# A change to a kernel

A Trainium2 kernel in raw Bass for eight cores. Each change is traced through the code before it is run; then its result is given, and at the end why.

## The inputs

From the reference program:

~~~python
D_MODEL = 1024
BATCH = 8
SEQ = 2048
DEPTH = 1
HEAD_DIM = 64
ATTN_HEADS = 8
DILATION_GROUPS = ((128, 1), (512, 4), (2048, 16))
N_GROUPS = len(DILATION_GROUPS)
ATTN_WIDTH = ATTN_HEADS * HEAD_DIM
QKV_WIDTH = N_GROUPS * ATTN_WIDTH
BLOCK = 128
ROPE_THETA = 10000.0
NEG_INF = -1e30
SSM_GROUP = 16
SSM_GROUPS = 32
SSM_WIDTH = SSM_GROUP * SSM_GROUPS
SSM_STATE = 64
DT_MIN = 1e-3
DT_MAX = 1e-1
N_BRANCH = 2
IN_WIDTH = 3 * QKV_WIDTH + SSM_WIDTH + N_BRANCH * D_MODEL
D_FF = -(-(8 * D_MODEL) // (3 * 256)) * 256
DN_ALPHA = (2.0 * DEPTH) ** 0.25
DN_BETA = (8.0 * DEPTH) ** -0.25
LN_EPS = 1e-5
def setup_inputs(seed: int = 0) -> dict:
    key = jax.random.key(seed)
    ks = jax.random.split(key, 24)
    f32 = jnp.float32
    L = DEPTH
    def nrm(k, shape, scale):
        return jax.random.normal(k, shape, f32) * scale
    x = jax.random.normal(ks[0], (BATCH, SEQ, D_MODEL), f32)
    w_in = nrm(ks[1], (L, D_MODEL, IN_WIDTH), D_MODEL ** -0.5)
    b_gate = nrm(ks[2], (L, N_BRANCH, D_MODEL), 0.02)
    w_attn_br = nrm(ks[3], (L, ATTN_WIDTH, D_MODEL), ATTN_WIDTH ** -0.5)
    w_ssm_br = nrm(ks[4], (L, SSM_WIDTH, D_MODEL), SSM_WIDTH ** -0.5)
    w_out = nrm(ks[5], (L, D_MODEL, D_MODEL), DN_BETA * D_MODEL ** -0.5)
    ssm_a_re = -0.5 + nrm(ks[6], (L, SSM_GROUPS, SSM_STATE), 0.01)
    ssm_a_im = (math.pi * jnp.arange(SSM_STATE, dtype=f32))[None, None, :] + nrm(ks[7], (L, SSM_GROUPS, SSM_STATE), 0.01)
    ssm_log_dt = jax.random.uniform(ks[8], (L, SSM_GROUPS), f32, math.log(DT_MIN), math.log(DT_MAX))
    ssm_b_re = nrm(ks[9], (L, SSM_GROUPS, SSM_STATE, SSM_GROUP), (2 * SSM_GROUP) ** -0.5)
    ssm_b_im = nrm(ks[10], (L, SSM_GROUPS, SSM_STATE, SSM_GROUP), (2 * SSM_GROUP) ** -0.5)
    ssm_c_re = nrm(ks[11], (L, SSM_GROUPS, SSM_GROUP, SSM_STATE), SSM_STATE ** -0.5)
    ssm_c_im = nrm(ks[12], (L, SSM_GROUPS, SSM_GROUP, SSM_STATE), SSM_STATE ** -0.5)
    ssm_d = nrm(ks[13], (L, SSM_WIDTH), 1.0)
    w_glu = nrm(ks[14], (L, SSM_WIDTH, 2 * SSM_WIDTH), SSM_WIDTH ** -0.5)
    ln1_g = 1.0 + nrm(ks[15], (L, D_MODEL), 0.02)
    ln1_b = nrm(ks[16], (L, D_MODEL), 0.02)
    w_ff_gate = nrm(ks[17], (L, D_MODEL, D_FF), D_MODEL ** -0.5)
    w_ff_up = nrm(ks[18], (L, D_MODEL, D_FF), D_MODEL ** -0.5)
    w_ff_down = nrm(ks[19], (L, D_FF, D_MODEL), DN_BETA * D_FF ** -0.5)
    ln2_g = 1.0 + nrm(ks[20], (L, D_MODEL), 0.02)
    ln2_b = nrm(ks[21], (L, D_MODEL), 0.02)
    return {"x": x, "w_in": w_in, "b_gate": b_gate, "w_attn_br": w_attn_br,
            "w_ssm_br": w_ssm_br, "w_out": w_out, "ssm_a_re": ssm_a_re,
            "ssm_a_im": ssm_a_im, "ssm_log_dt": ssm_log_dt, "ssm_b_re": ssm_b_re,
            "ssm_b_im": ssm_b_im, "ssm_c_re": ssm_c_re, "ssm_c_im": ssm_c_im,
            "ssm_d": ssm_d, "w_glu": w_glu, "ln1_g": ln1_g, "ln1_b": ln1_b,
            "w_ff_gate": w_ff_gate, "w_ff_up": w_ff_up, "w_ff_down": w_ff_down,
            "ln2_g": ln2_g, "ln2_b": ln2_b}
~~~

## The kernel

This version passes the check below. Parts that the changes do not touch are left out, as marked.

~~~python
import math
from contextlib import ExitStack
import numpy as np
import concourse.bass as bass
import concourse.mybir as mybir
from concourse.bass_utils import run_bass_kernel_spmd
F32 = mybir.dt.float32
BF16 = mybir.dt.bfloat16
I32 = mybir.dt.int32
AF = mybir.ActivationFunctionType
ALU = mybir.AluOpType
S_LEN = 2048
D = 1024
# ... lines 14 to 23 left out
def _consts():
    c = {}
    c["ident"] = np.eye(128, dtype=np.float32)
    half = 32
# ... lines 28 to 38 left out
def build_program():
    nc = bass.Bass("TRN2", target_bir_lowering=False)
    def din(name, shape, dt=F32):
        return nc.dram_tensor(name, list(shape), dt, kind="ExternalInput").ap()
# ... lines 43 to 59 left out
    w_fd_d = din("w_ff_down", [128, 22, D])
    out_d = nc.dram_tensor("out", [S_LEN, D], F32, kind="ExternalOutput").ap()
    hscr = nc.dram_tensor("hscr", [S_LEN, D], F32, kind="Internal").ap()
    mscr = nc.dram_tensor("mscr", [4, 128, 5, 2048], BF16, kind="Internal").ap()
    escr = nc.dram_tensor("escr", [4, 128, 2, 1024], F32, kind="Internal").ap()
    gtb = nc.dram_tensor("gtb", [8, 128, NKT, 2, 128], BF16, kind="Internal").ap()
    ffb = nc.dram_tensor("ffb", [11, 128, NKT, 2, 256], BF16, kind="Internal").ap()
    brb = nc.dram_tensor("brb", [128, 20, 1024], BF16, kind="Internal").ap()
    fdb = nc.dram_tensor("fdb", [128, 22, D], BF16, kind="Internal").ap()
    kscr = nc.dram_tensor("kscr", [32, 16, KROW], BF16, kind="Internal").ap()
    def at(name, word, shape, dt):
        return nc.alloc_sbuf_tensor_at(name, list(shape), dt, offset=SBUF0 + 4 * word)
    class Arena:
        def __init__(self, word):
            self.word = word
        def take(self, name, shape, dt):
            n = 1
            for v in shape[1:]:
                n *= v
            t = at(name, self.word, shape, dt)
            self.word += n // 2 if dt == BF16 else n
            assert SBUF0 + 4 * self.word <= 229368, name
            return t
    fixed = Arena(0)
    xT = fixed.take("xT", [128, NKT, S_LEN], BF16)
    ident = fixed.take("ident", [128, 128], BF16)
# ... lines 86 to 89 left out
    A0 = fixed.word
# ... lines 91 to 94 left out
    YgT = at("YgT", A0 + 4096, [128, 4, 4, 512], BF16)
    ar = Arena(A0 + 4096)
# ... lines 97 to 109 left out
    ECB = [at("ECB%d" % i, A0 + 2048 * i, [128, 2, 1024], F32) for i in range(2)]
# ... lines 111 to 114 left out
    W1B = [at("W1B%d" % i, A0 + 12288 + 1024 * i, [128, 2048], BF16) for i in range(2)]
    WDB = [at("WDB%d" % i, A0 + 14336 + 1024 * i, [128, 2048], BF16) for i in range(2)]
    GX = at("GX", A0 + 16384, [128, 2048], F32)
    GX2 = at("GX2", A0 + 29696, [128, 2048], F32)
    PEX, PTU, PKI = (at(nm, A0 + 16384 + 544 * i, [128, 32, 17], F32) for i, nm in enumerate(("PEX", "PTU", "PKI")))
# ... lines 120 to 125 left out
    ULB = [at("ULB%d" % i, A0 + 2048 + 512 * i, [128, 1024], BF16) for i in range(4)]
    KSB = at("KSB", A0 + 31744, [128, 4, 2, KROW], BF16)
    ar = Arena(A0 + 41984)
    X2 = ar.take("X2", [128, 32, 16], F32)
# ... lines 130 to 169 stand in the diff
    PSALL = es.enter_context(nc.psum_tensor("ps", [128, 8, 512], F32))
    PS = [PSALL[:, i, :] for i in range(8)]
    def sem(name):
        return es.enter_context(nc.semaphore(name))
    def sems(name, n):
        return [sem("%s%d" % (name, i)) for i in range(n)]
    d_ident, d_ssmc, d_rope = sem("d_ident"), sem("d_ssmc"), sem("d_rope")
    d_xin = sems("d_xin", 8)
    d_wqkv = sems("d_wqkv", 2)
    d_wu, d_wv0 = sem("d_wu"), sem("d_wv0")
# ... lines 180 to 187 stand in the diff
    d_xj, d_hs, d_out, d_hj = sems("d_xj", 2), sems("d_hs", 4), sems("d_out", 2), sems("d_hj", 2)
    p_xt, a_xev = sem("p_xt"), sem("a_xev")
    g_vones = sem("g_vones")
    p_proj, v_rmul, v_q, g_q = sem("p_proj"), sem("v_rmul"), sem("v_q"), sem("g_q")
    p_v, a_vev = sem("p_v"), sem("a_vev")
    p_qk, a_exp, g_sel, p_pv, v_acc = sem("p_qk"), sem("a_exp"), sem("g_sel"), sem("p_pv"), sem("v_acc")
    a_nln, a_nexp, v_norm = sem("a_nln"), sem("a_nexp"), sem("v_norm")
    v_gen, a_gen = sem("v_gen"), sem("a_gen")
    p_u, a_uev, p_ul, a_ul = sem("p_u"), sem("a_uev"), sem("p_ul"), sem("a_ul")
# ... lines 197 to 203 stand in the diff
    p_wo, v_res, v_st, a_sq, v_nb, a_ln, v_lg, g_lb = (sem("p_wo"), sem("v_res"), sem("v_st"), sem("a_sq"),
                                                       sem("v_nb"), sem("a_ln"), sem("v_lg"), sem("g_lb"))
    a_hb, p_ht, v_ht = sem("a_hb"), sem("p_ht"), sem("v_ht")
    p_ff, a_sg, v_at, p_dn = sem("p_ff"), sem("a_sg"), sem("v_at"), sem("p_dn")
# ... lines 208 to 214 left out
    for it in range(6):
        for blk in range(16):
            count += len(key_blocks(it, blk))
# ... lines 218 to 223 stand in the diff
    def chunks(t, n):
        return t.rearrange("p (k c) -> p k c", k=n)
    V = {}
    def dve_program(e):
# ... lines 228 to 234 left out
        for it in range(6):
            for bi in range(16):
# ... lines 237 to 243 left out
                if it == 3:
                    for m in NORM_MUL.get(bi, ()):
                        norm_mul(e, 0, m)
                if it == 0 and bi == 0:
# ... lines 248 to 255 stand in the diff
        c, half = divmod(u, 2)
        n = it * 8 + c
        qk, tc = divmod(c, 4)
        ps = PS[2 * (c % 2) + half if it == 0 else 6 + half]
        csl = slice(tc * 512, (tc + 1) * 512)
        cs, sn = cosT[:, csl], sinT[:, csl]
        e.wait_ge(p_proj, 2 * n + half + 1)
        if half == 0:
            if n:
                e.wait_ge(v_q, n)
            e.tensor_tensor(out=RA[:], in0=ps, in1=cs, op=ALU.mult).then_inc(v_rmul, 1)
            if n >= 2:
                e.wait_ge(g_q, n - 1)
# ... lines 269 to 295 left out
        if (it, bi) in PHASE_STEPS:
# ... lines 297 to 303 left out
    def norm_mul(e, hq, m):
        if hq == 0 and m == 0:
            for i in range(2):
                e.wait_ge(d_es[i], 32)
        tc, pr = divmod(m, 2)
        csl = slice(tc * 512, (tc + 1) * 512)
        e.wait_ge(a_nexp, 8 * hq + m + 1)
        for i in range(2):
            e.tensor_tensor(out=attnT[64 * i:64 * i + 64, tc, 2 * hq + pr, :], in0=ACC[0:64, 2 * pr + i, csl],
                            in1=ZT[0:64, i, :], op=ALU.mult).then_inc(v_norm, 1)
    k = [0]
    def mark(ins):
        k[0] += 1
        return ins.then_inc(v_gen, 1)
# ... lines 318 to 320 left out
    def tt(e, out, in0, in1, op):
        own(e)
        mark(e.tensor_tensor(out=out, in0=in0, in1=in1, op=op))
    def ts(e, out, in0, s1, op0):
        own(e)
        mark(e.tensor_scalar(out=out, in0=in0, scalar1=s1, scalar2=None, op0=op0))
    def cp(e, out, in_):
        own(e)
        mark(e.tensor_copy(out=out, in_=in_))
    def magnitude(e, out, in_):
        own(e)
        mark(e.scalar_tensor_tensor(out=out, in0=in_, scalar=-1.0, in1=in_, op0=ALU.mult, op1=ALU.max))
# ... lines 333 to 345 left out
    def dve_prepare(e):
# ... lines 347 to 371 left out
        mark(e.reciprocal(out=sc(iDEN), in_=sc(iDEN)))
# ... lines 373 to 410 left out
        for q in range(4):
# ... lines 412 to 423 left out
            V["xr", q] = k[0]
# ... lines 425 to 427 left out
    def phases(e, q, step):
        ec = ECB[q % 2]
        if step == 0:
            if q >= 2:
                e.wait_ge(d_es[q % 2], 16)
            tt(e, ec[:, 1, :].rearrange("p (g c) -> p g c", g=8),
               CIDX.rearrange("p (o c) -> p o c", o=1).to_broadcast([128, 8, 128]),
               over_cols(TH16[:, 8 * q:8 * q + 8], 128), ALU.mult)
        elif step == 1:
            cp(e, ec[:, 0, :].bitcast(I32), ec[:, 1, :])
        elif step == 2:
            cp(e, ec[:, 0, :], ec[:, 0, :].bitcast(I32))
        else:
# ... lines 441 to 491 stand in the diff
            j = 4 * c + i
            for nh in range(2):
                hsl = slice(nh * 512, (nh + 1) * 512)
# ... lines 495 to 500 left out
                e.scalar_tensor_tensor(out=HT1[i][:, hsl], in0=XJ[j % 2][:, hsl], scalar=ALPHA, in1=PS[6 + nh],
# ... lines 502 to 505 left out
            for nh in range(2):
                e.bn_stats(out=STC[:, i, 6 * nh:6 * nh + 6], in_=HT1[i][:, nh * 512:(nh + 1) * 512]).then_inc(v_st, 1)
# ... lines 508 to 609 left out
    def pe_program(e):
# ... lines 611 to 616 left out
        for it in range(6):
            for bi in range(16):
# ... lines 619 to 622 left out
                    projection(e, it + 1, todo[1:])
                else:
# ... lines 625 to 632 stand in the diff
        for u in us:
            if u < 16:
# ... lines 635 to 637 left out
    def qk_proj(e, it, u):
        c, half = divmod(u, 2)
# ... lines 640 to 643 left out
        if it == 0:
            bank = 2 * (c % 2) + half
            if c >= 2:
                e.wait_ge(v_rmul, 4 * (n - 2) + 2 + 2 * half)
        else:
            bank = 6 + half
# ... lines 650 to 703 left out
    def pe_prepare(e):
        def transpose_x(j):
# ... lines 706 to 708 left out
            pst = PS[6 + j % 2].bitcast(BF16)
# ... lines 710 to 712 left out
        def input_map(q):
            e.wait_ge(v_gen, V["ls", q])
            for hb in range(2):
                if q:
                    e.wait_ge(a_w1, 2 * (q - 1) + hb + 1)
                pst = PS[2 + hb].bitcast(BF16)
                for i in range(8):
                    g8, mh = divmod(8 * hb + i, 2)
# ... lines 721 to 733 left out
        def chunk_inputs(q):
            e.wait_ge(a_uev, 16)
            for hb in range(2):
                n = 2 * q + hb
                e.wait_ge(*((a_xev, 16) if n < 2 else (a_ul, n - 1)))
                pst = PS[6 + hb].bitcast(BF16)
                for i in range(8):
                    g8, mh = divmod(8 * hb + i, 2)
# ... lines 742 to 769 left out
        for q in range(3):
            chunk_inputs(q)
# ... lines 772 to 836 stand in the diff
                    if f >= 2:
                        e.wait_ge(v_ys if which == 0 else a_glu, n - 1)
                    elif tc:
                        e.wait_ge(v_ma if which == 0 else v_ms, tc * 8 - 1 + f)
                    col = (f + 4 * which) * 128
                    for kt in range(4):
                        ins = e.matmul(PS[2 * (f % 2) + which], lhsT=Wglu[:, kt, col:col + 128], rhs=YgT[:, tc, kt, :],
                                       start=(kt == 0), stop=(kt == 3))
                    ins.then_inc(p_glu, 1)
            for dt in range(8):
                n = tc * 8 + dt
                if n < 8:
                    e.wait_ge(d_wgf[n % NWG], 16 * (n // NWG + 1))
                else:
                    e.wait_ge(d_wg[n % NWG], 16 * (n // NWG - (1 if n % NWG < 2 else 0)))
                for br in range(2):
# ... lines 853 to 856 left out
                    for kt in range(NKT):
                        ins = e.matmul(PS[4 + br], lhsT=WG[n % NWG][:, kt, br, :], rhs=xT[:, kt, csl],
                                       start=(kt == 0), stop=(kt == NKT - 1))
                    ins.then_inc(p_gate, 1)
                if dt < 2:
                    e.wait_ge(v_ys, tc * 4 + 3 + dt)
# ... lines 863 to 869 stand in the diff
                ins.then_inc(p_ba, 1)
                e.wait_ge(*((v_ys, tc * 4 + 4) if dt < 2 else (v_ms, n - 1)))
                for kt in range(4):
                    ins = e.matmul(PS[1 + 2 * (n % 2)], lhsT=Wsb[:, kt, dt * 128:(dt + 1) * 128],
# ... lines 874 to 884 left out
    def mix_proj(e, c):
        if c == 0:
            e.wait_ge(d_wo, 16)
# ... lines 888 to 897 left out
    def h_transpose(e, c):
        for j in range(4 * c, 4 * c + 4):
# ... lines 900 to 904 left out
            pst = PS[4 + j % 2].bitcast(BF16)
# ... lines 906 to 944 left out
    def act_program(e):
        act_prepare(e)
        for it in range(6):
            for bi in range(16):
# ... lines 949 to 951 left out
                        if u >= 16:
                            values_out(e, it + 1, u - 16)
# ... lines 954 to 959 stand in the diff
                    e.wait_ge(v_gen, V["turn", q])
# ... lines 961 to 969 stand in the diff
        n = 16 * it + bi
        nk = len(key_blocks(it, bi))
        e.wait_ge(p_qk, n + 1)
        if n >= 2:
            e.wait_ge(p_pv, n - 1)
        e.activation(out=PB[bi % 2][:, :, 0:nk, :],
                     in_=PSALL[:, 0:4, 0:nk * 128].rearrange("p h (k q) -> p h k q", k=nk),
                     func=AF.Exp, scale=0.125).then_inc(a_exp, 1)
    def norm_exp(e, hq, m):
        tc, pr = divmod(m, 2)
        n = 8 * hq + m
        e.wait_ge(v_acc, 48 * (hq + 1))
        if n:
            e.wait_ge(a_nexp, n)
        e.activation(out=ZT[64:128, :, :], in_=ACC[64:128, 2 * pr:2 * pr + 2, tc * 512:(tc + 1) * 512],
                     func=AF.Ln).then_inc(a_nln, 1)
        e.wait_ge(a_nln, n + 1)
        if n:
            e.wait_ge(v_norm, 2 * n)
        e.activation(out=ZT[0:64, :, :], in_=ZT[64:128, :, :], func=AF.Exp, scale=-1.0).then_inc(a_nexp, 1)
# ... lines 990 to 994 left out
    def act_prepare(e):
# ... lines 996 to 1047 left out
        for s_ in range(16):
# ... lines 1049 to 1052 left out
            e.activation(out=U_sb[:, :, 15 - s_, :], in_=PS[s_ % 2].rearrange("p (g h) -> p g h", g=32),
                         func=AF.Copy).then_inc(a_uev, 1)
        for q in range(3):
            chunk_out(q)
# ... lines 1057 to 1074 stand in the diff
    def ln_norm(e, c, i):
        e.wait_ge(v_nb, 2 * c + 2)
        e.activation(out=HT1[i][:], in_=HT1[i][:], func=AF.Identity, scale=STC[:, i, 15:16],
                     bias=STC[:, i, 16:17]).then_inc(a_ln, 1)
    def ln_cast(e, c, i):
# ... lines 1080 to 1082 left out
        e.activation(out=HB[i][:], in_=HT1[i][:], func=AF.Copy).then_inc(a_hb, 1)
    def act_mix(e):
        for tc in range(4):
            for f in range(4):
# ... lines 1087 to 1090 left out
                elif tc:
# ... lines 1092 to 1133 left out
    def pool_program(e):
# ... lines 1135 to 1139 left out
        def load_qkv(it):
# ... lines 1141 to 1143 left out
            if it >= 2:
                e.wait_ge(p_v, 8 * (it - 1))
# ... lines 1146 to 1149 left out
        def copies(it):
            if it == 0:
                e.wait_ge(d_ks, 16 * 16)
                for lo, src in ((0, w_glu_d), (4, w_ab_d), (8, w_sb_d)):
                    e.dma_start(out=brb[:, lo:lo + 4, :], in_=src).then_inc(d_cb, 16)
            if it == 1:
# ... lines 1156 to 1164 stand in the diff
        for j in range(4, 8):
            load_x(j)
# ... lines 1167 to 1180 left out
        for it in range(6):
            for bi in range(16):
                mask(e, it, bi)
                if it < 5:
                    for u in units(bi):
                        if u < 16 and u % 2:
                            rope_add(e, it + 1, u // 2)
# ... lines 1188 to 1194 stand in the diff
        n = it * 8 + c
        qk, tc = divmod(c, 4)
        e.wait_ge(v_rmul, 4 * n + 4)
        e.tensor_tensor(out=(Qg if qk == 0 else Kg)[it % 2][:, 1, tc * 512:(tc + 1) * 512], in0=RC[n % 2][:],
                        in1=RD[n % 2][:], op=ALU.add).then_inc(g_q, 1)
    def mask(e, it, bi):
        e.wait_ge(a_exp, 16 * it + bi + 1)
        for ki, kb in enumerate(key_blocks(it, bi)):
# ... lines 1203 to 1206 left out
    def load_x_rows(e, j):
        if j >= 2:
            e.wait_ge(v_res, 2 * (j - 1))
        e.dma_start(out=XJ[j % 2][:], in_=x_tiles[j]).then_inc(d_xj[j % 2], 16)
    def ln_shift(e, c, i):
        j = 4 * c + i
        e.wait_ge(v_lg, j + 1)
        e.tensor_tensor(out=HT1[i][:], in0=HT1[i][:], in1=LN1[:, 1, :], op=ALU.add).then_inc(g_lb, 1)
# ... lines 1215 to 1225 stand in the diff
            e.dma_start(out=WG[n % NWG][:], in_=w_gate_d[n]).then_inc(d_wgf[n % NWG], 16)
        for n in range(6):
            load_wg(n)
        for tc in range(4):
            for dt in range(8):
                n = tc * 8 + dt
                e.wait_ge(v_ms, n + 1)
                if tc >= 2 and dt == 0:
                    e.wait_ge(p_wo, 8 * (tc - 1))
                e.tensor_tensor(out=MX[tc % 2][:, dt, :], in0=TM[n % 2][0][:], in1=TM[n % 2][1][:],
                                op=ALU.add).then_inc(g_mx, 1)
# ... lines 1237 to 1252 left out
    def pool_ffn(e):
        for j in range(16):
            e.wait_ge(v_lg, 17 + j)
            e.tensor_tensor(out=PRE[j % 2][:], in0=PRE[j % 2][:], in1=LN2[:, 1, :], op=ALU.add).then_inc(g_lb, 1)
            e.wait_ge(g_lb, 17 + j)
            e.dma_start(out=o_tiles[j], in_=PRE[j % 2][:]).then_inc(d_out[j % 2], 16)
    def sp_program(e):
# ... lines 1260 to 1264 left out
        e.wait_ge(v_gen, V["ls", 1])
        e.dma_start(out=cosT[:], in_=cos_d).then_inc(d_rope, 16)
# ... lines 1267 to 1280 stand in the diff
        store_chunk(1)
        store_chunk(2)
        store_maps(3)
        store_chunk(3)
        for q in range(4):
            e.wait_ge(v_gen, V["tap", q])
# ... lines 1287 to 1290 left out
        for q in range(4):
            wi = mscr[q, :, 3:5, :].rearrange("p a (g m c) -> p (a g) m c", g=4, m=2)
            for mh in range(2):
                for s_ in range(8):
                    o = (8 * mh + s_) * 16
                    e.dma_start(out=wi[16 * s_:16 * s_ + 16, :, mh, :],
                                in_=kscr[8 * q:8 * q + 8, :, o:o + 256].rearrange("g h c -> h g c")).then_inc(d_kx, 16)
        for q in range(4):
            e.wait_ge(a_ec, 2 * q + 2)
            e.dma_start(out=escr[q], in_=ECB[q % 2][:]).then_inc(d_es[q % 2], 16)
        for i in range(2):
            e.wait_ge(d_w1s[i], 32)
            e.wait_ge(d_wds[i], 32)
            e.wait_ge(d_es[i], 32)
# ... lines 1305 to 1326 stand in the diff
            e.wait_ge(d_wgf[n % NWG], 16 * (n // NWG + 1))
            e.dma_start(out=gtb[n], in_=WG[n % NWG][:]).then_inc(d_gs[n % NWG], 16)
        def load_wg(n):
            e.wait_ge(p_gate, 2 * (n - NWG) + 2)
            if n < 16:
                e.wait_ge(d_gs[(n - 8) % NWG], 16 * ((n - 8) // NWG + 1))
                if n < 14:
                    e.wait_ge(d_gs[n % NWG], 16 * ((n - NWG) // NWG + 1))
            e.dma_start(out=WG[n % NWG][:], in_=gtb[n % 8]).then_inc(d_wg[n % NWG], 16)
# ... lines 1336 to 1339 left out
        def load_h_rows(j):
            e.wait_ge(v_res, 32 + 2 * (j - 1) if j >= 2 else 32)
            e.wait_ge(d_hs[j % 4], 16 * (j // 4 + 1))
            e.dma_start(out=XJ[j % 2][:], in_=hscr[j * 128:(j + 1) * 128, :]).then_inc(d_hj[j % 2], 16)
# ... lines 1344 to 1349 stand in the diff
        store_wg(6)
        store_wg(7)
        for n in range(8, 32):
            load_wg(n)
            if n == 24:
                e.wait_ge(d_cf, 176)
                e.wait_ge(p_ba, 16)
                load_wf(0)
# ... lines 1358 to 1368 stand in the diff
        e.wait_ge(v_ms, 32)
        e.wait_ge(g_mx, 32)
        e.dma_start(out=Wdn[:, 0:14, :], in_=fdb[:, 0:14, :]).then_inc(d_wdn, 16)
        loaded = 7
        for qt in range(4):
# ... lines 1374 to 1376 left out
            for kk in range(qt * 11, qt * 11 + 11):
# ... lines 1378 to 1380 left out
                if kk == 4:
                    e.wait_ge(p_wo, 32)
                    e.dma_start(out=Wdn[:, 14:22, :], in_=fdb[:, 14:22, :]).then_inc(d_wdn, 16)
# ... lines 1384 to 1440 left out
    for it in range(6):
# ... lines 1442 to 1468 left out
~~~

## The check

Each version is built for the chip and then run in the instruction-level simulator with its race detector on. The run must end, and the outputs must be finite and agree with the reference within bounds. A version can fail by a data race, a semaphore race, a deadlock, NaN or inf, wrong values, a read of memory that it has not written, or a refusal by the build. The simulator fills memory that was never written with NaN and refuses most reads of bytes that still belong to an earlier tile.

## Change 1, to the kernel above

~~~diff
--- before.py
+++ after.py
@@ -130,40 +130,41 @@
     Y1 = ar.take("Y1", [128, 32, 16], F32)
     Y2 = ar.take("Y2", [128, 32, 16], F32)
     PR = ar.take("PR", [128, 32, 17], F32)
-    MQ = [at("MQ%d" % i, A0 + o, [128, 5, 2048], BF16) for i, o in enumerate((16384, 23552))]
-    WI = [MQ[i][:, 3:5, :].rearrange("p a (g m c) -> p (a g) m c", g=4, m=2) for i in range(2)]
-    EQ = [at("EQ%d" % i, A0 + o, [128, 2, 1024], F32) for i, o in enumerate((21504, 33792))]
-    Ytok = at("Ytok", A0 + 28672, [128, 16, 128], BF16)
-    ar = Arena(A0 + 29696)
-    BM1 = ar.take("BM1", [128, 1024], F32)
-    BM2 = ar.take("BM2", [128, 1024], F32)
-    BSW = ar.take("BSW", [128, 1024], F32)
-    BGS = ar.take("BGS", [128, 1024], F32)
-    HP = at("HP", A0 + 35840, [128, 8, 128], BF16)
+    EQ = [at("EQ%d" % i, A0 + o, [128, 2, 1024], F32) for i, o in enumerate((19456, 33792))]
+    SCA = [at("SCA%d" % i, A0 + o, [128, 2, 2048], BF16) for i, o in enumerate((21504, 35840))]
+    SCB = [at("SCB%d" % i, A0 + o, [128, 3, 2048], BF16) for i, o in enumerate((23552, 26624))]
+    WI = [SCB[i][:, 1:3, :].rearrange("p a (g m c) -> p (a g) m c", g=4, m=2) for i in range(2)]
+    ar = Arena(A0 + 16384)
+    BM1 = ar.take("BM1", [128, 512], F32)
+    BM2 = ar.take("BM2", [128, 512], F32)
+    BGS = ar.take("BGS", [128, 512], F32)
+    HP = ar.take("HP", [128, 8, 128], BF16)
+    Ytok = ar.take("Ytok", [128, 16, 128], BF16)
     YS = [at("YS%d" % i, A0 + 16384 + 1024 * i, [128, 4, 512], BF16) for i in range(2)]
-    Wglu = at("Wglu", A0 + 12288, [128, 4, 1024], BF16)
-    Wab = at("Wab", A0 + 14336, [128, 4, 1024], BF16)
-    Wsb = at("Wsb", A0 + 36352, [128, 4, 1024], BF16)
+    Wglu = at("Wglu", A0 + 29696, [128, 4, 1024], BF16)
+    Wab = at("Wab", A0 + 31744, [128, 4, 1024], BF16)
+    Wsb = at("Wsb", A0 + 38400, [128, 4, 1024], BF16)
     Wo = at("Wo", A0 + 40448, [128, 8, 1024], BF16)
     MX = [at("MX%d" % i, A0 + o, [128, 8, 512], BF16) for i, o in enumerate((18432, 22016))]
     WG = [at("WG%d" % i, A0 + o, [128, NKT, 2, 128], BF16)
-          for i, o in enumerate((9216, 10240, 11264, 38400, 39424, 20480))]
+          for i, o in enumerate((20480, 9216, 10240, 11264, 36352, 37376))]
     NWG = 6
     GT = [[at("GT%d%d" % (i, b), A0 + 35328 + 512 * i + 256 * b, [128, 512], BF16) for b in range(2)] for i in range(2)]
-    TM = [[at("TM%d%d" % (i, b), A0 + 33280 + 1024 * i + 512 * b, [128, 512], F32) for b in range(2)] for i in range(2)]
+    TM = [[at("TM%d%d" % (i, b), A0 + (33792 + 1024 * i + 512 * b - 512 if i + b else 29184), [128, 512], F32)
+           for b in range(2)] for i in range(2)]
     LN1 = at("LN1", A0 + 24064, [128, 2, D], F32)
-    HT1 = [at("HT1%d" % i, A0 + 26112 + 1024 * i, [128, D], F32) for i in range(4)]
-    XJ = [at("XJ%d" % i, A0 + 30208 + 1024 * i, [128, D], F32) for i in range(2)]
-    HB = [at("HB%d" % i, A0 + o, [128, D], BF16) for i, o in enumerate((32256, 32768, 8192, 8704))]
+    HT1 = [at("HT1%d" % i, A0 + 12288 + 1024 * i, [128, D], F32) for i in range(4)]
+    XJ = [at("XJ%d" % i, A0 + 26112 + 1024 * i, [128, D], F32) for i in range(2)]
+    HB = [at("HB%d" % i, A0 + o, [128, D], BF16) for i, o in enumerate((28160, 28672, 8192, 8704))]
     DDG = at("DDG", A0 + 44544, [128, 4, 2, 16], F32)
     STC = at("STC", A0 + 44544, [128, 4, 17], F32)
     LN2 = at("LN2", A0 + 24064, [128, 2, D], F32)
     Wdn = at("Wdn", A0 + 33280, [128, 22, D], BF16)
     WF = [at("WF%d" % i, A0 + o, [128, NKT, 2, 256], BF16)
-          for i, o in enumerate((0, 4096, 12288, 6144, 2048, 14336, 10240))]
+          for i, o in enumerate((0, 4096, 6144, 2048, 31232, 10240, 29184))]
     NWS = 7
     AT = at("AT", A0 + 16384, [128, 22, 512], BF16)
-    PRE = [at("PRE%d" % i, A0 + 26112 + 1024 * i, [128, D], F32) for i in range(2)]
+    PRE = [at("PRE%d" % i, A0 + 12288 + 1024 * i, [128, D], F32) for i in range(2)]
     SG = at("SG", A0 + 9216, [128, 512], F32)
     ST = [at("ST%d" % i, A0 + 44616 + 32 * i, [128, 32], F32) for i in range(2)]
     es = ExitStack()
@@ -180,8 +181,8 @@
     d_prm, d_bc, d_ddg = sem("d_prm"), sem("d_bc"), sem("d_ddg")
     d_w1s, d_wds, d_uls, d_ks, d_es = sems("d_w1s", 2), sems("d_wds", 2), sems("d_uls", 4), sem("d_ks"), sems("d_es", 2)
     d_kx = sem("d_kx")
-    d_mq, d_eq = sems("d_mq", 2), sems("d_eq", 2)
-    d_wbr, d_wg, d_wo = sem("d_wbr"), sems("d_wg", NWG), sem("d_wo")
+    d_ma, d_mb, d_eq = sems("d_ma", 2), sems("d_mb", 2), sems("d_eq", 2)
+    d_wgl, d_wbr, d_wg, d_wo = sem("d_wgl"), sem("d_wbr"), sems("d_wg", NWG), sem("d_wo")
     d_wgf, d_gs = sems("d_wgf", NWG), sems("d_gs", NWG)
     d_cf, d_cd, d_cb = sem("d_cf"), sem("d_cd"), sem("d_cb")
     d_ln1, d_ln2, d_wdn, d_wf = sem("d_ln1"), sem("d_ln2"), sem("d_wdn"), sems("d_wf", NWS)
@@ -197,7 +198,8 @@
     g_zero, p_w1, a_w1, p_km, a_km, a_wd = (sem("g_zero"), sem("p_w1"), sem("a_w1"),
                                                     sem("p_km"), sem("a_km"), sem("a_wd"))
     a_ec, g_hp0 = sem("a_ec"), sem("g_hp0")
-    p_bu, a_sw, p_y, a_gel, p_yt = sem("p_bu"), sem("a_sw"), sem("p_y"), sem("a_gel"), sem("p_yt")
+    p_bu, a_sw, p_y, a_gel, p_yt, a_yg = (sem("p_bu"), sem("a_sw"), sem("p_y"), sem("a_gel"), sem("p_yt"),
+                                           sem("a_yg"))
     p_glu, a_glu, v_ys = sem("p_glu"), sem("a_glu"), sem("v_ys")
     p_gate, a_gate, p_ba, p_bs, v_ma, v_ms, g_mx = (sem("p_gate"), sem("a_gate"), sem("p_ba"), sem("p_bs"),
                                                     sem("v_ma"), sem("v_ms"), sem("g_mx"))
@@ -218,6 +220,11 @@
             n_masks[it, blk] = count
     def units(bi):
         return range(3 * bi // 2, 3 * (bi + 1) // 2)
+    SCAN_STEPS = {1: ("s", 0), 2: ("s", 1), 3: ("y", 0), 4: ("s", 2), 5: ("y", 1), 6: ("t", 0), 7: ("s", 3),
+                  8: ("y", 2), 9: ("s", 4), 10: ("y", 3), 11: ("t", 1), 12: ("s", 5), 13: ("y", 4), 14: ("s", 6),
+                  15: ("y", 5)}
+    def scan_step(it, bi):
+        return SCAN_STEPS.get(bi, ("", 0)) if it == 5 else ("", 0)
     def block_cols(t, d, bi):
         r, b = divmod(bi, S_LEN // (128 * d))
         return t[:, b * 128 * d:(b + 1) * 128 * d].rearrange("p (a r) -> p a r", r=d)[:, :, r]
@@ -248,8 +255,14 @@
                     for i in range(2):
                         e.wait_ge(d_w1s[i], 32)
                         e.wait_ge(d_wds[i], 32)
+                kind, h = scan_step(it, bi - 1)
+                if kind == "s":
+                    states_out(e, h)
+                kind, h = scan_step(it, bi)
+                if kind == "s":
+                    states_scan(e, h)
                 accumulate(e, it, bi)
-        dve_scan(e)
+        dve_scan_end(e)
         dve_mix(e)
         dve_ffn(e)
     def rope(e, it, u):
@@ -441,51 +454,46 @@
             tt(e, ec[:, 1, :], ec[:, 1, :], ec[:, 0, :], ALU.subtract)
             magnitude(e, ec[:, 0, :], ec[:, 1, :])
             V["turn", q] = k[0]
-    def states_scan(e, q):
-        ec, es2 = EQ[q % 2][:, 0, :], EQ[q % 2][:, 1, :]
-        e.wait_ge(d_eq[q % 2], 16 * (q // 2 + 1))
-        e.wait_ge(p_bu, q + 1)
-        tt(e, BM1[:], PSALL[:, 0:2, :].rearrange("p b c -> p (b c)"), ec, ALU.mult)
-        tt(e, BM2[:], PSALL[:, 2:4, :].rearrange("p b c -> p (b c)"), es2, ALU.mult)
-        V["bm", q] = k[0]
+    def phase_tiles(h):
+        q, csl = h // 2, slice(512 * (h % 2), 512 * (h % 2) + 512)
+        return EQ[q % 2][:, 0, csl], EQ[q % 2][:, 1, csl]
+    def states_scan(e, h):
+        ec, es2 = phase_tiles(h)
+        e.wait_ge(d_eq[h // 2 % 2], 16 * (h // 4 + 1))
+        e.wait_ge(p_bu, h + 1)
+        if h == 0:
+            e.wait_ge(g_q, 48)
+        tt(e, BM1[:], PS[6], ec, ALU.mult)
+        tt(e, BM2[:], PS[7], es2, ALU.mult)
+        V["bm", h] = k[0]
         tt(e, BM1[:], BM1[:], BM2[:], ALU.add)
-        if q:
-            e.wait_ge(a_sw, 2 * q)
-        for g8 in range(8):
-            gg = 8 * q + g8
-            if g8 == 0:
+        for i in range(4):
+            gg = 4 * h + i
+            if i == 0:
                 own(e)
-            mark(e.tensor_tensor_scan(out=BGS[:, g8 * 128:(g8 + 1) * 128],
+            mark(e.tensor_tensor_scan(out=BGS[:, i * 128:(i + 1) * 128],
                                       data0=RHO16[:, gg:gg + 1].to_broadcast([128, 128]),
-                                      data1=BM1[:, g8 * 128:(g8 + 1) * 128], initial=0.0,
+                                      data1=BM1[:, i * 128:(i + 1) * 128], initial=0.0,
                                       op0=ALU.mult, op1=ALU.add))
-        V["scan", q] = k[0]
-    def states_out(e, q):
-        ec, es2 = EQ[q % 2][:, 0, :], EQ[q % 2][:, 1, :]
+        V["scan", h] = k[0]
+    def states_out(e, h):
+        ec, es2 = phase_tiles(h)
         tt(e, BM1[:], BGS[:], ec, ALU.mult)
-        e.wait_ge(a_sw, 2 * (q + 1))
-        tt(e, BM2[:], BSW[:], es2, ALU.mult)
-        if q:
-            e.wait_ge(p_y, 4 * q)
-        tt(e, HP[:, :, 1:128], BM1[:].rearrange("p (g c) -> p g c", g=8)[:, :, 0:127],
-           BM2[:].rearrange("p (g c) -> p g c", g=8)[:, :, 0:127], ALU.subtract)
-        V["hp", q] = k[0]
-    def y_out(e, q):
-        for hb in range(2):
-            e.wait_ge(p_yt, 2 * q + hb + 1)
-            cp(e, YgT[:, :, q, :].rearrange("p a (c t) -> p a c t", t=16)[:, :, :, 8 * hb:8 * hb + 8],
-               PS[6 + hb].bitcast(BF16).rearrange("p (t a c) -> p a c t", t=8, a=4))
-        V["yg", q] = k[0]
-    def dve_scan(e):
-        states_scan(e, 0)
-        for m in range(8):
+        e.wait_ge(a_sw, 2 * (h + 1))
+        tt(e, BM2[:], BM2[:], es2, ALU.mult)
+        if h >= 2:
+            e.wait_ge(p_y, 2 * (h - 1))
+        tt(e, HP[:, 4 * (h % 2):4 * (h % 2) + 4, 1:128], BM1[:].rearrange("p (g c) -> p g c", g=4)[:, :, 0:127],
+           BM2[:].rearrange("p (g c) -> p g c", g=4)[:, :, 0:127], ALU.subtract)
+        V["hp", h] = k[0]
+    def dve_scan_end(e):
+        norm_mul(e, 1, 0)
+        states_scan(e, 7)
+        for m in range(1, 3):
             norm_mul(e, 1, m)
-        states_out(e, 0)
-        for q in range(1, 4):
-            states_scan(e, q)
-            states_out(e, q)
-            y_out(e, q - 1)
-        y_out(e, 3)
+        states_out(e, 7)
+        for m in range(3, 8):
+            norm_mul(e, 1, m)
     MEAN, VAR, ROOT, RSTD, SHIFT = (STC[:, :, 12 + i] for i in range(5))
     def ln_stats(e, c):
         for i in range(4):
@@ -625,8 +633,19 @@
                     projection(e, it + 1, todo[1:])
                     if it < 5:
                         scores(e, it + 1, 0)
+                kind, n = scan_step(it, bi)
+                if kind == "s":
+                    chunk_states(e, n)
+                elif kind == "y":
+                    chunk_outputs(e, n)
+                elif kind == "t":
+                    turn_outputs(e, n)
                 values(e, it, bi)
-        pe_scan(e)
+        turn_outputs(e, 2)
+        chunk_states(e, 7)
+        chunk_outputs(e, 6)
+        chunk_outputs(e, 7)
+        turn_outputs(e, 3)
         pe_mix(e)
         pe_ffn(e)
     def projection(e, it, us):
@@ -772,65 +791,67 @@
         input_map(3)
         taps(3)
         chunk_inputs(3)
-    def pe_scan(e):
-        def chunk_states(q):
-            mq = MQ[q % 2]
-            e.wait_ge(d_mq[q % 2], 16 * (q // 2 + 1))
-            if q:
-                e.wait_ge(v_gen, V["bm", q - 1])
-            else:
-                e.wait_ge(a_exp, 96)
-            for g8 in range(8):
-                w = mq[:, 0, g8 * 256:(g8 + 1) * 256]
-                u = mq[:, 2, g8 * 256:(g8 + 1) * 256]
-                csl = slice((g8 % 4) * 128, (g8 % 4) * 128 + 128)
+    def chunk_states(e, h):
+        sca = SCA[h // 2 % 2]
+        if h % 2 == 0:
+            e.wait_ge(d_ma[h // 2 % 2], 32 * (h // 4 + 1))
+        if h == 0:
+            e.wait_ge(a_vev, 48)
+        elif h == 1:
+            e.wait_ge(v_gen, V["bm", 0])
+        elif h % 2 == 0 or h < 3:
+            e.wait_ge(a_gel, 2 * (h - 1))
+        else:
+            e.wait_ge(a_yg, h - 1)
+        for i in range(4):
+            g8 = 4 * (h % 2) + i
+            w = sca[:, 1, g8 * 256:(g8 + 1) * 256]
+            u = sca[:, 0, g8 * 256:(g8 + 1) * 256]
+            csl = slice(i * 128, i * 128 + 128)
+            for mh in range(2):
+                ins = e.matmul(PS[6][:, csl], lhsT=w[:, mh * 128:(mh + 1) * 128],
+                               rhs=u[:, mh * 128:(mh + 1) * 128], start=(mh == 0), stop=(mh == 1))
+            for half in range(2):
                 for mh in range(2):
-                    ins = e.matmul(PS[g8 // 4][:, csl], lhsT=w[:, mh * 128:(mh + 1) * 128],
-                                   rhs=u[:, mh * 128:(mh + 1) * 128], start=(mh == 0), stop=(mh == 1))
-                for half in range(2):
-                    for mh in range(2):
-                        ins = e.matmul(PS[2 + g8 // 4][64 * half:64 * half + 64, csl],
-                                       lhsT=w[:, mh * 128 + 64 * (1 - half):mh * 128 + 64 * (1 - half) + 64],
-                                       rhs=u[:, mh * 128:(mh + 1) * 128], start=(mh == 0), stop=(mh == 1),
-                                       tile_position=(0, 64 * half))
-            ins.then_inc(p_bu, 1)
-        chunk_states(0)
-        for q in range(4):
-            if q < 3:
-                chunk_states(q + 1)
-            mq = MQ[q % 2]
-            e.wait_ge(v_gen, V["hp", q])
-            if q == 0:
-                e.wait_ge(g_hp0, 1)
-            for gp in range(4):
-                if 4 * q + gp >= 2:
-                    e.wait_ge(a_gel, 4 * q + gp - 1)
-                else:
-                    e.wait_ge(v_acc, 96)
-                for i in range(2):
-                    g8 = gp * 2 + i
-                    osl = PS[4 + gp % 2][:, i * 256:(i + 1) * 256]
-                    u = mq[:, 2, g8 * 256:(g8 + 1) * 256]
-                    e.matmul(osl, lhsT=u[:, 0:128], rhs=WI[q % 2][:, g8, 0, :], start=True, stop=False)
-                    e.matmul(osl, lhsT=u[:, 128:256], rhs=WI[q % 2][:, g8, 1, :], start=False, stop=False)
-                    ins = e.matmul(osl, lhsT=HP[:, g8, :], rhs=mq[:, 1, g8 * 256:(g8 + 1) * 256], start=False, stop=True)
-                ins.then_inc(p_y, 1)
-            e.wait_ge(a_gel, 4 * (q + 1))
-            if q:
-                e.wait_ge(v_gen, V["yg", q - 1])
-            else:
-                e.wait_ge(a_vev, 48)
-            for hb in range(2):
-                pst = PS[6 + hb].bitcast(BF16)
-                for i in range(8):
-                    ins = e.transpose(pst[:, i * 128:(i + 1) * 128], Ytok[:, hb * 8 + i, :], ident[:])
-                ins.then_inc(p_yt, 1)
+                    ins = e.matmul(PS[7][64 * half:64 * half + 64, csl],
+                                   lhsT=w[:, mh * 128 + 64 * (1 - half):mh * 128 + 64 * (1 - half) + 64],
+                                   rhs=u[:, mh * 128:(mh + 1) * 128], start=(mh == 0), stop=(mh == 1),
+                                   tile_position=(0, 64 * half))
+        ins.then_inc(p_bu, 1)
+    def chunk_outputs(e, h):
+        q = h // 2
+        sca, scb = SCA[q % 2], SCB[q % 2]
+        if h % 2 == 0:
+            e.wait_ge(d_mb[q % 2], 16 * (q // 2 + 1))
+        e.wait_ge(v_gen, V["hp", h])
+        if h == 0:
+            e.wait_ge(g_hp0, 1)
+        if h < 7:
+            e.wait_ge(v_gen, V["bm", h + 1])
+        else:
+            e.wait_ge(a_gel, 14)
+        for gp in range(2):
+            for i in range(2):
+                g8 = 4 * (h % 2) + gp * 2 + i
+                osl = PS[6 + gp][:, i * 256:(i + 1) * 256]
+                u = sca[:, 0, g8 * 256:(g8 + 1) * 256]
+                e.matmul(osl, lhsT=u[:, 0:128], rhs=WI[q % 2][:, g8, 0, :], start=True, stop=False)
+                e.matmul(osl, lhsT=u[:, 128:256], rhs=WI[q % 2][:, g8, 1, :], start=False, stop=False)
+                ins = e.matmul(osl, lhsT=HP[:, g8, :], rhs=scb[:, 0, g8 * 256:(g8 + 1) * 256], start=False, stop=True)
+            ins.then_inc(p_y, 1)
+    def turn_outputs(e, q):
+        e.wait_ge(a_gel, 4 * (q + 1))
+        for hb in range(2):
+            pst = PS[6 + hb].bitcast(BF16)
+            for i in range(8):
+                ins = e.transpose(pst[:, i * 128:(i + 1) * 128], Ytok[:, hb * 8 + i, :], ident[:])
+            ins.then_inc(p_yt, 1)
     def pe_mix(e):
         def mixing(tc):
             csl = slice(tc * 512, (tc + 1) * 512)
             if tc == 0:
-                e.wait_ge(d_wbr, 16)
-                e.wait_ge(v_gen, V["yg", 3])
+                e.wait_ge(d_wgl, 16)
+                e.wait_ge(a_yg, 8)
             for f in range(4):
                 n = tc * 4 + f
                 for which in range(2):
@@ -863,7 +884,7 @@
                 else:
                     e.wait_ge(v_ma, n - 1)
                 if n == 0:
-                    e.wait_ge(d_wbr, 48)
+                    e.wait_ge(d_wbr, 32)
                 for kt in range(4):
                     ins = e.matmul(PS[2 * (n % 2)], lhsT=Wab[:, kt, dt * 128:(dt + 1) * 128], rhs=attnT[:, tc, kt, :],
                                    start=(kt == 0), stop=(kt == 3))
@@ -954,6 +975,13 @@
                 if it == 3:
                     for m in NORM_LN.get(bi, ()):
                         norm_exp(e, 0, m)
+                kind, h = scan_step(it, bi - 1)
+                if kind == "s":
+                    swap(e, h)
+                elif kind == "y":
+                    gelu(e, h)
+                elif kind == "t":
+                    y_out(e, h)
                 if (it, bi) in PHASE_SINES:
                     q = PHASE_SINES[it, bi]
                     ec = ECB[q % 2]
@@ -961,9 +989,17 @@
                     e.activation(out=ec[:, 1, :], in_=ec[:, 1, :], func=AF.Sin, scale=SGN).then_inc(a_ec, 1)
                     e.activation(out=ec[:, 0, :], in_=ec[:, 0, :], func=AF.Sin, scale=-TWO_PI,
                                  bias=math.pi / 2).then_inc(a_ec, 1)
-        for m in range(8):
+        gelu(e, 5)
+        norm_exp(e, 1, 0)
+        y_out(e, 2)
+        norm_exp(e, 1, 1)
+        swap(e, 7)
+        gelu(e, 6)
+        norm_exp(e, 1, 2)
+        gelu(e, 7)
+        y_out(e, 3)
+        for m in range(3, 8):
             norm_exp(e, 1, m)
-        act_scan(e)
         act_mix(e)
         act_ffn(e)
     def exponential(e, it, bi):
@@ -1057,18 +1093,27 @@
         input_map_out(3)
         taps_out(3)
         chunk_out(3)
-    def act_scan(e):
-        for q in range(4):
-            e.wait_ge(v_gen, V["scan", q])
-            e.activation(out=BSW[0:64, :], in_=BGS[64:128, :], func=AF.Copy).then_inc(a_sw, 1)
-            e.activation(out=BSW[64:128, :], in_=BGS[0:64, :], func=AF.Copy).then_inc(a_sw, 1)
-            for gp in range(4):
-                e.wait_ge(p_y, 4 * q + gp + 1)
-                if q and gp == 0:
-                    e.wait_ge(p_yt, 2 * q)
-                e.activation(out=Ytok[:].rearrange("p t (g h) -> p g t h", g=8)[:, gp * 2:gp * 2 + 2, :, :],
-                             in_=PS[4 + gp % 2].rearrange("p (k t h) -> p k t h", k=2, t=16),
-                             func=AF.Gelu_apprx_tanh).then_inc(a_gel, 1)
+    def swap(e, h):
+        e.wait_ge(v_gen, V["scan", h])
+        e.activation(out=BM2[0:64, :], in_=BGS[64:128, :], func=AF.Copy).then_inc(a_sw, 1)
+        e.activation(out=BM2[64:128, :], in_=BGS[0:64, :], func=AF.Copy).then_inc(a_sw, 1)
+    def gelu(e, h):
+        for gp in range(2):
+            e.wait_ge(p_y, 2 * h + gp + 1)
+            if h >= 2 and h % 2 == 0 and gp == 0:
+                e.wait_ge(p_yt, h)
+            g8 = 4 * (h % 2) + 2 * gp
+            e.activation(out=Ytok[:].rearrange("p t (g h) -> p g t h", g=8)[:, g8:g8 + 2, :, :],
+                         in_=PS[6 + gp].rearrange("p (k t h) -> p k t h", k=2, t=16),
+                         func=AF.Gelu_apprx_tanh).then_inc(a_gel, 1)
+    def y_out(e, q):
+        if q == 0:
+            e.wait_ge(v_q, 48)
+        for hb in range(2):
+            e.wait_ge(p_yt, 2 * q + hb + 1)
+            e.activation(out=YgT[:, :, q, :].rearrange("p a (c t) -> p a c t", t=16)[:, :, :, 8 * hb:8 * hb + 8],
+                         in_=PS[6 + hb].bitcast(BF16).rearrange("p (t a c) -> p a c t", t=8, a=4),
+                         func=AF.Copy).then_inc(a_yg, 1)
     def ln_root(e, c):
         e.wait_ge(v_st, 13 * c + 13)
         e.activation(out=ROOT, in_=ROOT, func=AF.Sqrt).then_inc(a_sq, 1)
@@ -1156,9 +1201,9 @@
                 e.dma_start(out=brb[:, 12:20, :], in_=w_out_d).then_inc(d_cb, 16)
             for kk in {1: (0, 1), 2: (2, 3, 4, 5), 3: (6, 7, 8, 9), 4: (10,)}.get(it, ()):
                 e.dma_start(out=ffb[kk], in_=w_ff_d[kk]).then_inc(d_cf, 16)
-            if it >= 4:
-                fsl = slice(11 * (it - 4), 11 * (it - 3))
-                e.dma_start(out=fdb[:, fsl, :], in_=w_fd_d[:, fsl, :]).then_inc(d_cd, 16)
+            if it == 4:
+                e.dma_start(out=fdb[:, 0:11, :], in_=w_fd_d[:, 0:11, :]).then_inc(d_cd, 16)
+                e.dma_start(out=fdb[:, 11:22, :], in_=w_fd_d[:, 11:22, :]).then_inc(d_cd, 16)
         for j in range(4):
             load_x(j)
         e.dma_start(out=WB[0][:, :, 512:768], in_=w_qkv_d[0][:, :, 512:768]).then_inc(d_wv0, 16)
@@ -1188,7 +1233,11 @@
                 if bi == 0:
                     if it < 4:
                         load_qkv(it + 2)
-                    copies(it)
+                    if it < 5:
+                        copies(it)
+                    else:
+                        e.wait_ge(g_q, 48)
+                        e.memset(HP[:, :, 0:1], 0.0).then_inc(g_hp0, 1)
         pool_mix(e)
         pool_ffn(e)
     def rope_add(e, it, c):
@@ -1215,11 +1264,13 @@
         e.wait_ge(g_lb, j + 1)
         e.dma_start(out=hscr[j * 128:(j + 1) * 128, :], in_=HT1[i][:]).then_inc(d_hs[i], 16)
     def pool_mix(e):
-        e.wait_ge(v_norm, 32)
-        e.memset(HP[:, :, 0:1], 0.0).then_inc(g_hp0, 1)
         def load_wg(n):
-            if n == 5:
+            if n == 0:
                 e.wait_ge(p_y, 12)
+            if n == 1:
+                e.wait_ge(v_norm, 32)
+            if n == 4:
+                e.wait_ge(p_y, 16)
             if n >= NWG:
                 e.wait_ge(p_gate, 2 * (n - NWG) + 2)
                 e.wait_ge(d_gs[n % NWG], 16)
@@ -1267,14 +1318,14 @@
         e.dma_start(out=sinT[:], in_=sin_d).then_inc(d_rope, 16)
         def store_maps(q):
             e.wait_ge(a_w1, 2 * q + 2)
-            e.dma_start(out=mscr[q, :, 0, :], in_=W1B[q % 2][:]).then_inc(d_w1s[q % 2], 16)
+            e.dma_start(out=mscr[q, :, 1, :], in_=W1B[q % 2][:]).then_inc(d_w1s[q % 2], 16)
             e.wait_ge(a_wd, q + 1)
-            e.dma_start(out=mscr[q, :, 1, :], in_=WDB[q % 2][:]).then_inc(d_wds[q % 2], 16)
+            e.dma_start(out=mscr[q, :, 2, :], in_=WDB[q % 2][:]).then_inc(d_wds[q % 2], 16)
         def store_chunk(q):
             for hb in range(2):
                 n = 2 * q + hb
                 e.wait_ge(a_ul, n + 1)
-                e.dma_start(out=mscr[q, :, 2, hb * 1024:(hb + 1) * 1024], in_=ULB[n % 4][:]).then_inc(d_uls[n % 4], 16)
+                e.dma_start(out=mscr[q, :, 0, hb * 1024:(hb + 1) * 1024], in_=ULB[n % 4][:]).then_inc(d_uls[n % 4], 16)
         for q in range(3):
             store_maps(q)
         store_chunk(0)
@@ -1305,22 +1356,31 @@
         for i in range(4):
             e.wait_ge(d_uls[i], 32)
         e.wait_ge(d_kx, 64 * 16)
-        for q in range(4):
-            if q == 0:
-                e.wait_ge(v_q, 48)
-                e.wait_ge(g_q, 48)
-                e.wait_ge(p_v, 48)
-            elif q == 1:
-                e.wait_ge(p_pv, 80)
-            else:
+        def load_phases(q):
+            e.dma_start(out=EQ[q % 2][:], in_=escr[q]).then_inc(d_eq[q % 2], 16)
+            e.dma_start(out=SCA[q % 2][:, 0, :], in_=mscr[q, :, 0, :]).then_inc(d_ma[q % 2], 16)
+        def load_input_map(q):
+            e.dma_start(out=SCA[q % 2][:, 1, :], in_=mscr[q, :, 1, :]).then_inc(d_ma[q % 2], 16)
+        def load_kernels(q):
+            e.dma_start(out=SCB[q % 2][:], in_=mscr[q, :, 2:5, :]).then_inc(d_mb[q % 2], 16)
+        e.wait_ge(p_v, 40)
+        load_phases(0)
+        e.wait_ge(p_v, 48)
+        load_input_map(0)
+        e.wait_ge(p_qk, 80)
+        load_kernels(0)
+        e.wait_ge(p_pv, 80)
+        for q in range(1, 4):
+            if q >= 2:
                 e.wait_ge(p_y, 4 * (q - 1))
-            e.dma_start(out=MQ[q % 2][:], in_=mscr[q]).then_inc(d_mq[q % 2], 16)
-            e.dma_start(out=EQ[q % 2][:], in_=escr[q]).then_inc(d_eq[q % 2], 16)
-            if q == 2:
-                e.wait_ge(v_norm, 32)
-                e.wait_ge(d_cb, 64)
-                e.dma_start(out=Wglu[:], in_=brb[:, 0:4, :]).then_inc(d_wbr, 16)
+            load_phases(q)
+            load_input_map(q)
+            load_kernels(q)
+        e.wait_ge(p_qk, 96)
+        e.wait_ge(d_cb, 64)
+        e.dma_start(out=Wglu[:], in_=brb[:, 0:4, :]).then_inc(d_wgl, 16)
         e.dma_start(out=Wab[:], in_=brb[:, 4:8, :]).then_inc(d_wbr, 16)
+        e.wait_ge(p_pv, 96)
         e.dma_start(out=Wsb[:], in_=brb[:, 8:12, :]).then_inc(d_wbr, 16)
         lnt_v = lnt_d.rearrange("p (k d) -> p k d", k=4)
         def store_wg(n):
@@ -1344,6 +1404,7 @@
         for n in range(6):
             store_wg(n)
             if n == 2:
+                e.wait_ge(v_norm, 32)
                 e.dma_start(out=Wo[:], in_=brb[:, 12:20, :]).then_inc(d_wo, 16)
         e.wait_ge(p_y, 16)
         e.dma_start(out=LN1[:], in_=lnt_v[:, 0:2, :]).then_inc(d_ln1, 16)
@@ -1358,11 +1419,13 @@
                 load_wf(1)
         e.wait_ge(p_glu, 32)
         load_wf(2)
+        e.wait_ge(p_ba, 32)
         load_wf(3)
-        e.wait_ge(p_ba, 32)
         load_wf(4)
+        e.wait_ge(p_gate, 64)
         load_wf(5)
-        e.wait_ge(p_gate, 64)
+        e.wait_ge(v_ms, 32)
+        e.wait_ge(g_mx, 32)
         load_wf(6)
         e.wait_ge(d_cd, 32)
         e.wait_ge(p_bs, 32)
~~~

### Trace

1. Hunks in diff order.
 - Layout: MQ is split into SCA (u, W1) and SCB (WD, WI). EQ0, BM1, BM2, BGS, HP, Ytok, Wglu, Wab, Wsb, WG, TM, HT1, XJ, HB, WF and PRE move; BSW goes.
 - Semaphores: d_mq becomes d_ma and d_mb; d_wgl and a_yg are new. SCAN_STEPS is new.
 - DVE: states_scan and states_out run in eight half-groups inside iteration 5, with a tail interleaved with norm_mul. y_out leaves DVE.
 - PE: chunk_states, chunk_outputs and turn_outputs run inside iteration 5 on banks 6 and 7. d_wbr drops from 48 to 32.
 - ACT: swap, gelu and y_out are interleaved, with a new tail.
 - Pool: the fdb copies move to it == 4, the HP memset to it 5, bi 0; load_wg waits change.
 - SP: mscr rows are reordered; loads, Wo and WF order change.

2. Word ranges past A0.
 - EQ0 19456–21504, SCA0 21504–23552, SCB0 23552–26624, SCB1 26624–29696, EQ1 33792–35840, SCA1 35840–37888.
 - BM1 16384, BM2 16896, BGS 17408, HP 17920–18432, Ytok 18432–19456.
 - Nothing live together overlaps. Everything ends below the old maximum, so space is no question.

3. Are the loads early for what lay there? The allocations of WB, Qg, Kg, Vaug and RA to RD are left out.
 - WB slots are 3072 words each (8 x 768 BF16). `p_v, 40` closes iteration 4's weights, and EQ0 plus SCA0 row 0 is exactly 3072 words. `p_v, 48` covers the other slot.
 - `p_qk, 80` covers iteration 4's scores before SCB0; `p_pv, 80` precedes all q=1 loads.
 - Wglu and Wab wait `p_qk, 96`; Wsb waits `p_pv, 96`.
 The sizes fit these waits, though the unseen lines cannot be confirmed.

4. DRAM rows. store_chunk writes row 0, store_maps rows 1 and 2, and WI stays in 3:5. SCA row 0 is u and row 1 W1; SCB row 0 is WD and rows 1:3 WI. chunk_states uses `sca[:, 1` for w and `sca[:, 0` for u; chunk_outputs uses `scb[:, 0`. All agree.
 d_ma takes two DMAs per q: h=0 waits 32, h=4 waits 64, h=2 waits 32 and h=6 waits 64, each the full count. q=2 reloads wait p_y 4, after y1, which itself waited hp1, so EQ0, SCA0 and SCB0 are finished with. q=3 waits p_y 8, after y3.

5. Banks 6 and 7, by hand.
 - s0 waits a_vev 48; s1 waits bm0; y0 waits hp0 and bm1; s2 waits a_gel 2 (both gelu of h=0); y1 waits bm2; t0 waits a_gel 4; s3 waits a_yg 2, both y_out copies of q=0.
 - Middle: y2 waits bm3, s4 a_gel 6, y3 bm4, t1 a_gel 8, s5 a_yg 4.
 - Last: y4 bm5, s6 a_gel 10, y5 bm6, t2 a_gel 12, s7 a_yg 6, y6 bm7, y7 a_gel 14, t3 a_gel 16.
 Every reader is finished before the next writer. The Trainium skill's PSUM page says a first_mm clears the bits of the whole bank in the written quadrants; here each group in a bank ends before the next starts, so no open partial sum is lost.

6. BM2 reuse: could swap overwrite live data? swap waits V["scan", h], marked after BM1 += BM2. states_out waits a_sw 2(h+1) before multiplying BM2, and that wait also frees BGS for scan h+1. HP halves: states_out(h) waits p_y 2(h-1), which is y(h-2)'s second increment. Ytok: gelu(2) waits p_yt 2, gelu(4) 4, gelu(6) 6. These are exact.

7. Deadlock, crossing the queues.
 - ACT at bi handles the step of bi-1. At bi=2: DVE states_out(0) needs swap0 (ACT bi 2), which needs scan0 (DVE bi 1), which needs s0 (PE bi 1).
 - PE bi 3, y0, needs bm1 (DVE bi 2). PE bi 4, s2, needs gelu0 (ACT bi 4), which needs y0.
 - PE bi 7, s3, needs y_out0 (ACT bi 7), which needs t0 (PE bi 6).
 - DVE bi 15, out6, needs p_y 10 (y4, PE bi 13) and swap6 (ACT bi 15).
 Where exponential sits in the ACT body is left out. Each scan wait looks to work of an earlier block or the same one, so either place gives no cycle.

8. Tail. ACT: gelu5, norm_exp 0, y_out2, norm_exp 1, swap7, gelu6, norm_exp 2, gelu7, y_out3, norm_exp 3–7. DVE: norm_mul 0, scan7, norm_mul 1–2, out7, norm_mul 3–7.
 norm_exp 1 needs v_norm 18, from norm_mul 0. scan7 needs s7, after y_out2. swap7 needs scan7. norm_exp 2 needs v_norm 20, from norm_mul 1. out7 needs a_sw 16 and p_y 12. gelu7 needs y7, thus out7, thus norm_exp 2, already issued. It drains.

9. HP memset on Pool at it 5, bi 0: it lands among former rope temporaries. It waits g_q 48, and mask(5,0) before it waited a_exp 81, downstream of the scores on finished Q and K. DVE writes columns 1–127 only, and y0 waits g_hp0. The YgT writer is now ACT, with v_q 48 and the p_yt chain through scan0's g_q 48.

10. attnT: norm_mul 3–7 now run after hp7, so is the PE's read in mixing still ordered? It waits `v_ys, tc * 4 + 3 + dt`, a count from dve_mix, which follows dve_scan_end on the in-order DVE queue. Ordered. Gate banks 4 and 5 were last read by accumulate; t3 waits a_gel 16, and ACT's gelu6 and gelu7 follow norm_exp(1, 0) with its v_acc 96. Ordered too.

11. Mixing buffers.
 - WG0 (20480, in EQ0) waits p_y 12: y5, hence hp5, EQ0's last read. WG1–3 (ACC, by the old waits) wait v_norm 32. WG4 and WG5 (SCA1, Vaug1) wait p_y 16.
 - XJ over SCB: pool_mix waits p_y 16 in the first loop; the row loads are left out but follow it if they sit in the later lines.
 - TM00 over SCB1's end, GT over EQ1 and SCA1, YS over BM and HP are written after matmuls that follow y7.
 - Wo waits v_norm 32; LN1 waits p_y 16.
 d_wbr 32 now counts Wab and Wsb, with Wglu on d_wgl 16.

12. FFN. WF2 (YgT rows 2–3) waits p_glu 32. WF3 and WF4 wait p_ba 32, Wglu being finished. WF5 (WG2–3) waits p_gate 64. WF6 (TM00, Wglu) waits v_ms 32 and g_mx 32. Wdn's first 14 rows end at 40448, short of Wo, after p_bs 32. PRE still sits on HT1[0:2], as in the former layout. d_cd still reaches 32, both DMAs at it == 4.

13. Legality: the PSUM operands are one per DVE instruction; ACT reads PSUM as BF16 and writes SBUF, which the PSUM page permits. HP and Ytok stay in SBUF.

14. Weighing: no fault found. The riskiest new access is the early load of EQ0 and SCA0 over the QKV weights, closed by `e.wait_ge(p_v, 40)` as far as the slot size shows; next is the attnT read, closed by the v_ys wait. The forecast is a pass, with doubt left for the unseen allocations.

Verdict before the run: it passes the check (chance of passing: 83 in 100).

### Result

The version passed the check. It also gave the right result on a Trainium2 chip.

## Why change 1 passed

A near version failed with a semaphore race:

~~~text
SemaphoreRace: PE (I-7041) waits for semaphore $136 d_wbr >= 16, which can be met by SP (I-13105) (incremented it to 16) and also by SP (I-13108) (incremented it to 48): on hardware the wait may pass after either.
~~~

From that version to this one:

~~~diff
--- before.py
+++ after.py
@@ -162,5 +162,5 @@
     Wdn = at("Wdn", A0 + 33280, [128, 22, D], BF16)
     WF = [at("WF%d" % i, A0 + o, [128, NKT, 2, 256], BF16)
-          for i, o in enumerate((0, 4096, 29696, 6144, 2048, 31744, 10240))]
+          for i, o in enumerate((0, 4096, 6144, 2048, 31232, 10240, 29184))]
     NWS = 7
     AT = at("AT", A0 + 16384, [128, 22, 512], BF16)
@@ -183,5 +183,5 @@
     d_kx = sem("d_kx")
     d_ma, d_mb, d_eq = sems("d_ma", 2), sems("d_mb", 2), sems("d_eq", 2)
-    d_wbr, d_wg, d_wo = sem("d_wbr"), sems("d_wg", NWG), sem("d_wo")
+    d_wgl, d_wbr, d_wg, d_wo = sem("d_wgl"), sem("d_wbr"), sems("d_wg", NWG), sem("d_wo")
     d_wgf, d_gs = sems("d_wgf", NWG), sems("d_gs", NWG)
     d_cf, d_cd, d_cb = sem("d_cf"), sem("d_cd"), sem("d_cb")
@@ -851,5 +851,5 @@
             csl = slice(tc * 512, (tc + 1) * 512)
             if tc == 0:
-                e.wait_ge(d_wbr, 16)
+                e.wait_ge(d_wgl, 16)
                 e.wait_ge(a_yg, 8)
             for f in range(4):
@@ -885,5 +885,5 @@
                     e.wait_ge(v_ma, n - 1)
                 if n == 0:
-                    e.wait_ge(d_wbr, 48)
+                    e.wait_ge(d_wbr, 32)
                 for kt in range(4):
                     ins = e.matmul(PS[2 * (n % 2)], lhsT=Wab[:, kt, dt * 128:(dt + 1) * 128], rhs=attnT[:, tc, kt, :],
@@ -1379,5 +1379,5 @@
         e.wait_ge(p_qk, 96)
         e.wait_ge(d_cb, 64)
-        e.dma_start(out=Wglu[:], in_=brb[:, 0:4, :]).then_inc(d_wbr, 16)
+        e.dma_start(out=Wglu[:], in_=brb[:, 0:4, :]).then_inc(d_wgl, 16)
         e.dma_start(out=Wab[:], in_=brb[:, 4:8, :]).then_inc(d_wbr, 16)
         e.wait_ge(p_pv, 96)
@@ -1420,9 +1420,11 @@
         e.wait_ge(p_glu, 32)
         load_wf(2)
+        e.wait_ge(p_ba, 32)
         load_wf(3)
-        e.wait_ge(p_ba, 32)
         load_wf(4)
+        e.wait_ge(p_gate, 64)
         load_wf(5)
-        e.wait_ge(p_gate, 64)
+        e.wait_ge(v_ms, 32)
+        e.wait_ge(g_mx, 32)
         load_wf(6)
         e.wait_ge(d_cd, 32)
~~~

The delicate place is the wait before the first GLU matmul. SP issues Wglu and Wab back to back, with no wait between them, and Wsb after `e.wait_ge(p_pv, 96)`. In the near version all three raise d_wbr, and PE waits `e.wait_ge(d_wbr, 16)` for Wglu. Nothing makes Wglu's increment the first to count: the message says the wait can be met by the SP DMA that brought the count to 16 and also by the one that brought it to 48. The DMA page gives the chip's reason: completion is not FIFO per issuing engine, and DMAs in flight that share a semaphore can fill each other's count. The matmul could then read Wglu before it has landed.

Here Wglu alone raises d_wgl, so `e.wait_ge(d_wgl, 16)` has one source. Wab and Wsb share d_wbr, but the only printed wait on it is `e.wait_ge(d_wbr, 32)`, their full total, so their order does not matter. The kernel before the change had the partial wait too; there Wglu was issued inside `if q == 2:`, with the q = 3 wait on p_y and two loads before Wab. No printed line waits for Wglu to land before Wab is issued there, or holds Wab back until PE has passed its wait, so neither of these is why that version passed.

The other lines that differ move the WF slots and their waits, and do not touch d_wbr. They also end an overlap that the message does not report: the near version's WF slot at 31744 is 2048 words long and runs to 33792, past the start of Wdn at 33280.

The trace in hindsight. The forecast was right, but the near version's risk was only touched. Step 11 decides it: "d_wbr 32 now counts Wab and Wsb, with Wglu on d_wgl 16" has the right counts, yet does not say that a partial wait on a shared semaphore can race. Step 14 ranks the EQ0 load and attnT as riskiest and does not name this one.



Steps 3, 7 and 11 rested partly on left-out lines: the weight and rope allocations, the place of exponential, the row loads. The pass settles those for the simulator. The chip run gave the right result, which shows no more than that run.

To carry over. To be safe when loads are moved next to each other on one queue and share a semaphore, check that every wait on it is for the full total of what may be in flight; otherwise give the load that is waited for alone its own semaphore, or see that the increments its wait does not count are ordered after the wait or after those it counts.
